# A change to a kernel

A Trainium2 kernel in raw Bass. Each change is traced through the code before it is run; then its result is given, and at the end why.

## The inputs

From the reference program:

~~~python
D_MODEL = 1024
BATCH = 1
SEQ = 256
DEPTH = 1
HEAD_DIM = 64
N_HEADS_DSA = 8
N_HEADS_MOBA = 8
N_IDX_HEADS = 4
IDX_DIM = 64
DSA_TOPK = 256
MOBA_BLOCK = 256
MOBA_TOPK = 3
N_BUCKETS = 32
MAX_DISTANCE = 128
D_FF = 2816
Q_BLOCK = 128
MOBA_Q_CHUNK = 32
EPS = 1e-6
W_DSA = N_HEADS_DSA * HEAD_DIM
W_MOBA = N_HEADS_MOBA * HEAD_DIM
W_IDX_Q = N_IDX_HEADS * IDX_DIM
SPLIT_SIZES = (W_DSA, W_DSA, W_DSA, W_MOBA, W_MOBA, W_MOBA, W_IDX_Q, IDX_DIM, N_IDX_HEADS, 2 * D_MODEL)
SPLIT_POINTS = tuple(int(v) for v in np.cumsum(SPLIT_SIZES)[:-1])
D_IN = int(sum(SPLIT_SIZES))
N_HEADS = 8
V_DIM = 2 * HEAD_DIM
QK_WIDTH = N_HEADS * 2 * HEAD_DIM
ATTN_WIDTH = N_HEADS * V_DIM
LRU_WIDTH = D_MODEL
LRU_BLOCKS = 8
LRU_BLOCK = LRU_WIDTH // LRU_BLOCKS
CONV_WIDTH = 4
LRU_C = 8.0
D_FF_2 = 4 * D_MODEL
IN_WIDTH = 3 * QK_WIDTH // 2 * 0 + QK_WIDTH + QK_WIDTH + ATTN_WIDTH + 2 * LRU_WIDTH + 2 * D_MODEL
_drawn_inputs = setup_inputs
def setup_inputs(seed=0):
    out = dict(first_inputs(seed))
    for name, value in second_inputs(seed + 1).items():
        if name != "x":
            out[name + "_2"] = value
    return out
def setup_inputs(seed=0):
    import zlib
    import numpy as np
    out = dict(_drawn_inputs(seed))
    spreads = {}
    factors = {'ffn1_norm': 3.417,
     'mix_norm': 3.237,
     'b_gate': 4.936,
     'q_norm_dsa': 8.0,
     'k_norm_dsa': 8.0,
     'q_norm_moba': 8.0,
     'k_norm_moba': 8.0,
     'ffn2_norm': 6.012,
     'rel_bias': 3.342,
     'q_norm_g_2': 9.947,
     'k_norm_g_2': 10.338,
     'lambda_q1_2': 8.0,
     'lambda_k1_2': 7.015,
     'lambda_q2_2': 200.0,
     'subln_g_2': 26.92,
     'b_rg_a_2': 200.0,
     'b_rg_x_2': 200.0,
     'lambda_k2_2': 64.0,
     'conv_w_2': 32.592,
     'conv_b_2': 64.0,
     'w_rg_a_2': 64.0,
     'w_rg_x_2': 64.0,
     'lru_lambda_2': 64.0,
     'w_proj_rnn_2': 29.904,
     'norm_mlp_g_2': 8.0,
     'rel_bias_2': 2.867}
    for name, (base, spread) in spreads.items():
        noise = np.random.default_rng([zlib.crc32(name.encode()), seed]).standard_normal(out[name].shape)
        drawn = base * np.exp(spread * noise) if base else spread * noise
        out[name] = __import__('jax').numpy.asarray(drawn.astype(out[name].dtype))
    for name, factor in factors.items():
        out[name] = (out[name] * factor).astype(out[name].dtype)
    return out
~~~

## The kernel

This version passes the check below. Parts that the changes do not touch are left out, as marked.

~~~python
import math
from contextlib import ExitStack
import numpy as np
import concourse.bass as bass
from concourse import mybir
F32 = mybir.dt.float32
F32R = mybir.dt.float32r
U16 = mybir.dt.uint16
ACT = mybir.ActivationFunctionType
ALU = mybir.AluOpType
AX = mybir.AxisListType
P = 128
SEQ = 256
# ... lines 14 to 16 left out
W = 512
# ... lines 18 to 21 left out
NH = 8
# ... lines 23 to 27 left out
GU = 256
# ... lines 29 to 31 left out
SPAN = 3 * P
# ... lines 33 to 96 left out
LOADED = [n for n, kind in enumerate(KINDS) if kind not in OPERAND]
PAIR_AT = [(stage, i) for stage, pairs in enumerate(FIRST_PAIRS + (PAIRS,)) for i in pairs]
# ... lines 99 to 121 left out
M1_STEP = [21 + k for k in range(2 * NH)]
M1_LOGITS = {p: [k for k, q in enumerate(M1_STEP) if max(q - (k == 1), 0) == p] for p in range(M1_STEP[-1] + 1)}
# ... lines 124 to 137 left out
def at(seq, p):
    return seq.index(p) if p in seq else -1
def blocks(seq, p):
    return range(4 * seq.index(p), 4 * seq.index(p) + 4)
def half_of(seq, p):
    return slice(4 * seq.index(p), 4 * seq.index(p) + 4)
# ... lines 144 to 220 left out
def program(nc, a, out):
    ctx = ExitStack()
    with ctx:
# ... lines 224 to 242 left out
        sums = small[:, 56:88]
        inv = small[:, 88:120]
# ... lines 245 to 275 left out
        with scope() as s:
            bias_m = sb("bias_m", [P, NH, SEQ], F32, s)
            bias_a = sb("bias_a", [P, NH, SPAN], F32, s)
# ... lines 279 to 285 left out
            l1 = sb("l1", [P, 4, SPAN], F32, s)
            pt1 = sb("pt1", [P, 4, SPAN], F32, s)
# ... lines 288 to 295 left out
            with scope() as s2:
                idx = sb("idx", [P, NT, 448], F32, s2)
                idxt = sb("idxt", [P, 3, SEQ], F32, s2)
                score = sb("score", [P, SPAN], F32, s2)
                relus = sb("relus", [P, SPAN], F32, s2)
# ... lines 301 to 303 left out
        with scope() as s:
# ... lines 305 to 311 left out
            with scope() as s2:
# ... lines 313 to 316 left out
                l2 = sb("l2", [P, 2, 3, SPAN], F32, s2)
                pt2 = sb("pt2", [P, 2, SPAN], F32, s2)
# ... lines 319 to 365 left out
        S = bank[2:4]
# ... lines 367 to 407 left out
        dve_step = sem("dve_step")
# ... lines 409 to 427 left out
        h_p = sem("h_p")
        m_n = sem("m_n")
# ... lines 430 to 498 left out
        def _(sp_eng):
# ... lines 500 to 681 left out
            def quarter(k):
                t, h = BY_COLUMNS[k]
                cut = slice(h * W, (h + 1) * W)
                sp_eng.dma_start(resid[:, t, cut], x_view[:, t, cut]).then_inc(x_in[k], 16)
# ... lines 686 to 709 left out
            for j, name in enumerate(("conv_w_2", "conv_b_2", "b_rg_a_2", "b_rg_x_2", "lru_lambda_2")):
# ... lines 711 to 717 left out
            for j, name in enumerate(("mix_norm", "ffn2_norm", "norm_mix_g_2", "norm_mlp_g_2")):
# ... lines 719 to 721 left out
            for j, name in enumerate(("q_norm_dsa", "k_norm_dsa", "q_norm_moba", "k_norm_moba",
# ... lines 723 to 733 left out
            for c, (first, width, _) in enumerate(IN1):
# ... lines 735 to 745 left out
                if c == 3:
                    sp_eng.dma_start(bias_a[:, :, 0:SEQ], skewed(0, SEQ)).then_inc(bias_a_in, 16)
                    sp_eng.dma_start(bias_a[:, :, SEQ:SPAN], skewed(0, P)).then_inc(bias_a_in, 16)
# ... lines 749 to 777 left out
            for c, (first, _) in enumerate(IN2):
# ... lines 779 to 791 left out
                if c == 4:
                    for j, name in enumerate(("w_rg_a_2", "w_rg_x_2")):
# ... lines 794 to 832 left out
            for k, (t, first, width) in enumerate(((0, 0, W), (0, W, W), (1, 0, W), (1, W, W // 2),
# ... lines 834 to 839 left out
        def _(pool):
            steps = [0]
            def step(ins):
                steps[0] += 1
                ins.then_inc(pool_step, 1)
                pool.wait_ge(pool_step, steps[0])
            step(nc.gpsimd.memset(ident[:, :], 0.0))
            step(nc.gpsimd.affine_select(out=ident[:, :], in_=ident[:, :], compare_op=ALU.not_equal, fill=1.0,
# ... lines 848 to 855 left out
            def head_rstd(var_sem, rstd_sem, m, first):
                pool.wait_ge(var_sem, m + 1)
                s = slice(8 * (first + m), 8 * (first + m) + 8)
# ... lines 859 to 865 left out
            view = score[:, P:SPAN].rearrange("p (b j) -> p b j", b=2)
# ... lines 867 to 884 left out
            for b in range(8):
                pool.wait_ge(k_trev, 6 if b < 4 else 8)
                for tap in range(TAPS):
# ... lines 888 to 892 left out
                    else:
                        step(nc.gpsimd.tensor_scalar(rg[:, b, :], src, w, 0.0, ALU.mult, ALU.add))
                        ins = nc.gpsimd.tensor_tensor(xc[:, b, :], xc[:, b, :], rg[:, b, :], ALU.add)
                        if tap < TAPS - 1:
                            step(ins)
# ... lines 898 to 914 left out
        def _(act):
            done_by_act = {}
            def step(ins, signal=None):
                signal = act_step if signal is None else signal
                done_by_act[signal] = done_by_act.get(signal, 0) + 1
                ins.then_inc(signal, 1)
                act.wait_ge(signal, done_by_act[signal])
# ... lines 922 to 938 left out
            def split_hi_part(n, part):
# ... lines 940 to 943 left out
                cut = slice(2 * part, 2 * part + 2)
                ins = nc.scalar.activation(hi[s][:, cut, :], raw[r % RING][:, cut, :], ACT.Copy)
# ... lines 946 to 952 left out
            def turned_hi(r, k, dst, gains=None):
                t, b = ROUNDS[r][k]
                act.wait_ge(n_xt, 4 * r + k + 1)
                for j in range(4):
                    if gains is None and j > 0:
                        break
                    kt = slice(4 * b, 4 * b + 4) if gains is None else slice(4 * b + j, 4 * b + j + 1)
# ... lines 960 to 984 left out
            def sum_hi(stage, m):
                act.wait_ge(pairs.s_made, 5 * stage + (3, 5, 4, 6)[m - 1] - 1)
                cut = slice(4 * (m - 1), 4 * m)
                nc.scalar.activation(sums_h[stage][:, cut, :], x_block[m], ACT.Copy).then_inc(pairs.s_hi, 1)
# ... lines 989 to 1016 left out
            def ffn_planes(f, i, t):
# ... lines 1018 to 1020 left out
                cut = slice(i % 2 * GU, i % 2 * GU + GU)
                nc.scalar.activation(halves[:, t, :].rearrange("p (s c) -> p s c", s=2),
                                     hid[:, t, cut].bitcast(U16).rearrange("p (c s) -> p s c", s=2),
# ... lines 1024 to 1241 left out
            def plain_planes(i, t):
# ... lines 1243 to 1245 left out
                step(nc.scalar.activation(hid[:, t, :], (G, X)[i % 2][t][:, :], ACT.Relu, scale=rstd_x[:, t:t + 1]),
                     last.acted)
                step(nc.scalar.activation(hid[:, t, :], hid[:, t, :], ACT.Square))
# ... lines 1249 to 1251 left out
            def square(j, k):
                c = (c11, c21, c22, c12)[k]
                rstd = rstd_x[:, 0:1] if k in (0, 3) else rstd_x[:, 1:2]
                if k == 1:
                    act.wait_ge(used, pair_unit(j, "p4") + 1)
                    step(nc.scalar.activation(c, G[0][:, :], ACT.Relu, scale=rstd), last.acted)
                else:
                    act.wait_ge(pairs.added, 3 * j + (1, 0, 2, 3)[k])
                    step(nc.scalar.activation(c, c, ACT.Relu, scale=rstd))
                step(nc.scalar.activation(c, c, ACT.Square))
# ... lines 1262 to 1339 left out
            def half_squares(k):
                t, h = BY_COLUMNS[k]
                act.wait_ge(x_in[k], 16)
                cut = slice(h * W, (h + 1) * W)
                ins = nc.scalar.activation(xn[:, t, cut], resid[:, t, cut], ACT.Square,
                                           accum_out=(ss_left if h == 0 else ss_x)[:, t:t + 1])
                ins.then_inc(n_left if h == 0 else n_sq, 1)
            def second_hi(part):
# ... lines 1348 to 1352 left out
                cut = slice(2 * part, 2 * part + 2)
                ins = nc.scalar.activation(hi[2][:, cut, :], raw[2][:, cut, :], ACT.Copy)
# ... lines 1355 to 1380 left out
            for p in range(4 * len(IN1)):
# ... lines 1382 to 1390 left out
                if key is not None:
# ... lines 1392 to 1395 left out
                    if kk == "idx":
                        nc.scalar.activation(idxt[:, :, tt * P:(tt + 1) * P],
                                             X[0][:, 0:SPAN].rearrange("p (k c) -> p k c", c=P),
# ... lines 1399 to 1419 left out
                if M1_DOTS <= p < M1_DOTS + NIDX:
# ... lines 1421 to 1424 left out
                    nc.scalar.activation(relus[:, :], S[h % 2][:, 0:SPAN], ACT.Relu,
                                         scale=HD ** -0.5 * NIDX ** -0.5).then_inc(m_relu, 1)
                k = at(M1_STEP, p - 3)
                if k >= 0:
# ... lines 1429 to 1431 left out
                    nc.scalar.activation(pt1[:, k % 4, :], PT[:, 0:SPAN], ACT.Copy).then_inc(m_ptc, 1)
                if u == 1 and kind != "g":
# ... lines 1434 to 1439 left out
                    if kind == "idx":
                        step(nc.scalar.activation(idx[:, t, 0:320], G[t][:, 0:320], ACT.Copy, scale=rstd))
                        step(nc.scalar.activation(idx[:, t, 320:384], G[t][:, 256:320], ACT.Copy, scale=rstd))
# ... lines 1443 to 1460 left out
                k = at(M1_STEP, p - 1)
                if k >= 0:
                    act.wait_ge(h_l, k + 1)
                    for q, s in enumerate((slice(0, SEQ), slice(SEQ, SPAN))):
                        e = nc.scalar.activation(l1[:, k % 4, s], l1[:, k % 4, s], ACT.Exp,
                                                 bias=nmax[:, 2 * k + q:2 * k + q + 1],
                                                 accum_out=sums[:, 2 * k + q:2 * k + q + 1])
                    e.then_inc(h_p, 1)
                j = at(M1_OUT, p)
# ... lines 1470 to 1497 left out
            for p in range(4 * len(IN2)):
# ... lines 1499 to 1502 left out
                if p == 0:
                    for j, name in enumerate(("lambda_q1_2", "lambda_k1_2", "lambda_q2_2", "lambda_k2_2")):
# ... lines 1505 to 1512 left out
                if p == 8:
                    act.wait_ge(k_lamsum, 1)
                    nc.scalar.activation(lam[:, 2:4], lam[:, 0:2], ACT.Exp).then_inc(k_lamexp, 1)
                    step(nc.scalar.activation(sp[:, 0, :], cols[:, C_LAM:C_LAM + 8], ACT.Abs))
                    nc.scalar.activation(sp[:, 1, :], sp[:, 0, :], ACT.Exp, scale=-1.0).then_inc(k_spexp, 1)
                key = key_at(M2_T, p)
                if key is not None and key[0] in (1, 4):
# ... lines 1520 to 1524 left out
                    rows = slice(tt * P, (tt + 1) * P)
                    nc.scalar.activation(k_2[:, 4 * (cc // 3):4 * (cc // 3) + 4, rows], view, ACT.Copy,
                                         scale=cols[:, C_GAIN + 5:C_GAIN + 6]).then_inc(k_trev, 1)
                for h in range(NH):
                    if M2_STEP[2 * h + 1] + 4 == p:
# ... lines 1530 to 1532 left out
                        nc.scalar.activation(pt2[:, h % 2, :], PT[:, 0:SPAN], ACT.Copy).then_inc(k_ptc, 1)
                    if M2_STEP[2 * h + 1] + 5 == p:
                        act.wait_ge(k_pv, h + 1)
                        for tt, o in ((1, O[h % 2][:, P:SEQ]), (0, O[h % 2][:, 0:P])):
                            ins = nc.scalar.activation(xn[:, tt, h * P:(h + 1) * P], o, ACT.Copy,
                                                       scale=inv[:, 4 * h + 1 - tt:4 * h + 2 - tt])
# ... lines 1539 to 1567 left out
                k = at(M2_STEP, p - 1)
                if k >= 0:
                    h, half = k // 2, k % 2
                    act.wait_ge(h_l, 2 * NH + k + 1)
                    for q, s in enumerate((slice(0, SEQ), slice(SEQ, SPAN))):
                        e = nc.scalar.activation(l2[:, half, h % 3, s], l2[:, half, h % 3, s], ACT.Exp,
                                                 bias=nmax[:, 2 * k + q:2 * k + q + 1],
                                                 accum_out=sums[:, 2 * k + q:2 * k + q + 1])
                    e.then_inc(h_p, 1)
# ... lines 1577 to 1584 left out
                m = at(M2_OUT_T, p)
# ... lines 1586 to 1590 left out
                if M2_RI <= p < M2_RI + 8:
                    b = p - M2_RI
                    act.wait_ge(k_ri, b + 1)
                    step(nc.scalar.activation(rg[:, b, :], S[b % 2][:, 0:SEQ], ACT.Sigmoid,
# ... lines 1595 to 1620 left out
            def recurrence_hi(half):
                act.wait_ge(k_rnn, 4 * half + 4)
                act.wait_ge(used, U_P2)
                b = slice(4 * half, 4 * half + 4)
# ... lines 1625 to 1643 left out
        def _(dve):
            steps = [0]
            def step(ins):
                steps[0] += 1
                ins.then_inc(dve_step, 1)
                dve.wait_ge(dve_step, steps[0])
# ... lines 1650 to 1660 left out
            def split_lo_part(n, part, width=W, by_halves=False):
# ... lines 1662 to 1666 left out
                cut = slice(2 * part, 2 * part + 2)
                ins = nc.vector.tensor_tensor(lo[s][:, cut, 0:width], raw[slot(n) % RING][:, cut, 0:width],
                                              hi[s][:, cut, 0:width].bitcast(F32), ALU.subtract)
# ... lines 1670 to 1675 left out
            def turned_lo(r, k, dst_hi, dst, gains=None):
                t, b = ROUNDS[r][k]
                rows = slice(t * P, (t + 1) * P)
                dve.wait_ge(n_xh, 4 * r + k + 1)
                if gains is None:
                    kt = slice(4 * b, 4 * b + 4)
# ... lines 1682 to 1715 left out
            def x_sums(f, first, past):
# ... lines 1717 to 1719 left out
                for count, (dst, left, right, op) in enumerate((
# ... lines 1721 to 1731 left out
            def sum_lo(stage, m):
                dve.wait_ge(pairs.s_hi, 4 * stage + (1, 3, 2, 4)[m - 1])
                cut = slice(4 * (m - 1), 4 * m)
                nc.vector.tensor_tensor(sums_l[stage][:, cut, :], x_block[m], sums_h[stage][:, cut, :].bitcast(F32),
# ... lines 1736 to 1742 left out
            def ffn_hidden(f, i, t):
# ... lines 1744 to 1747 left out
                cut = slice(i % 2 * GU, i % 2 * GU + GU)
                nc.vector.scalar_tensor_tensor(hid[:, t, cut], src[:, GU:2 * GU], rstd_x[:, t:t + 1],
# ... lines 1750 to 2061 left out
            def logits(bank_, dst, bias, k, done):
                for q, (s, b) in enumerate(((slice(0, SEQ), bias[0]), (slice(SEQ, SPAN), bias[1]))):
# ... lines 2064 to 2069 left out
            def gated(q, t, gates, y0, ev, units, per):
# ... lines 2071 to 2079 left out
                else:
                    g = gates[:, t, c * W:(c + 1) * W]
                    step(nc.vector.tensor_tensor(g, src[:, :], g, ALU.mult))
# ... lines 2083 to 2097 left out
                split_lo(base + 2)
                variance(j, 0)
                norm_lo(j, 3)
                variance(j, 1)
            dve.wait_ge(gain0_tr, 1)
            nc.vector.tensor_copy(gain0[:, :], bank[2][:, 0:KT]).then_inc(gain0_done, 1)
            def slot_lo(n, j):
                if j < 3:
                    dve.wait_ge(first_hi, 3 * n + j + 1)
                else:
                    dve.wait_ge(hi_done, n + 1)
                ins = nc.vector.tensor_tensor(lo[n][:, j, :], raw[n][:, j, :], hi[n][:, j, :].bitcast(F32),
                                              ALU.subtract)
                ins.then_inc(first_lo if j < 3 else lo_done, 1)
            def first_turned_lo(k, j):
                t, b = BY_COLUMNS[k]
                if k == 0 and j < 3:
                    dve.wait_ge(first_xh, 1 + j)
                else:
                    dve.wait_ge(n_xh, k + 1)
                kt, rows = 4 * b + j, slice(t * P, (t + 1) * P)
                ins = nc.vector.scalar_tensor_tensor(xl[:, kt, rows], first_bank(k, j)[:, j * P:(j + 1) * P],
                                                     gain0[:, kt:kt + 1], xh[:, kt, rows].bitcast(F32),
                                                     ALU.mult, ALU.subtract)
                ins.then_inc(first_xl if j < 3 else n_xl, 1)
            def first_variance(t):
                dve.wait_ge(n_sq, t + 1)
                nc.vector.scalar_tensor_tensor(var_x[:, t:t + 1], ss_x[:, t:t + 1], 1.0 / D, var_left[:, t:t + 1],
                                               ALU.mult, ALU.add).then_inc(n_var, 1)
            def second_lo(part):
                if part == 0:
                    dve.wait_ge(first_hi, 7)
                else:
                    dve.wait_ge(hi_done, 3)
                cut = slice(2 * part, 2 * part + 2)
                ins = nc.vector.tensor_tensor(lo[2][:, cut, :], raw[2][:, cut, :], hi[2][:, cut, :].bitcast(F32),
                                              ALU.subtract)
                ins.then_inc(first_lo if part == 0 else lo_done, 1)
            first_turned_lo(0, 0)
            slot_lo(0, 0)
            for j in range(1, 4):
                first_turned_lo(0, j)
            for j in range(1, 4):
                slot_lo(0, j)
            for j in range(4):
                first_turned_lo(1, j)
            slot_lo(1, 0)
            for j in range(4):
                first_turned_lo(2, j)
            for j in range(1, 4):
                slot_lo(1, j)
            dve.wait_ge(n_left, 2)
            step(nc.vector.tensor_scalar(var_left, ss_left, 1.0 / D, EPS, ALU.mult, ALU.add))
            for j in range(4):
                first_turned_lo(3, j)
            second_lo(0)
            first_variance(0)
            def constants():
                dve.wait_ge(f_mm, 1)
                step(nc.vector.tensor_copy(cols[:, :], DB[1][0][:, 0:C_ROWS]))
                nc.vector.tensor_copy(ftab[:, 0:SEQ], DB[1][0][0:24, C_ROWS:C_ROWS + SEQ]).then_inc(ftab_done, 1)
                for g, scale in ((C_GAIN, HD ** -0.5), (C_GAIN + 2, HD ** -0.5), (C_GAIN + 4, HD ** -0.5),
                                 (C_SUB, 1.0 - LAMBDA_INIT)):
                    nc.vector.tensor_scalar(cols[:, g:g + 1], cols[:, g:g + 1], scale, None,
                                            ALU.mult).then_inc(cols_done, 1)
                dve.wait_ge(cols_done, 4)
                g = C_GAIN + 2
                nc.vector.tensor_tensor(cols[:, g:g + 1], cols[:, g:g + 1], cols[:, g + 1:g + 2],
                                        ALU.mult).then_inc(cols_done, 1)
                g = C_GAIN + 4
                nc.vector.tensor_tensor(cols[:, g + 1:g + 2], cols[:, g:g + 1], cols[:, g + 1:g + 2],
                                        ALU.mult).then_inc(cols_done, 1)
            ffn(ffns[0], width_of, constants)
            def head_sums(m, red, var, per, groups, col):
                sums_ = ss_q[:, col:col + groups]
                nc.vector.tensor_reduce(sums_, sq.rearrange("p (h c) -> p h c", c=per), AX.X, ALU.add).then_inc(red, 1)
                dve.wait_ge(red, m + 1)
                return nc.vector.tensor_scalar(sums_, sums_, 1.0 / per, EPS, ALU.mult, ALU.add)
            def head_scale(m, t, qn, rstd):
                dve.wait_ge(rstd, m + 1)
# ... lines 2178 to 2183 stand in the diff
                n = U_M1 + p // 2
                if M1_DOTS <= p < M1_DOTS + NIDX:
                    h = p - M1_DOTS
                    dve.wait_ge(m_relu, h + 1)
                    for s, tt in ((slice(0, SEQ), 1), (slice(SEQ, SPAN), 0)):
                        w = idx[:, tt, 384 + h:385 + h]
                        if h == 0:
                            ins = nc.vector.tensor_scalar(score[:, s], relus[:, s], w, None, ALU.mult)
                        else:
                            ins = nc.vector.scalar_tensor_tensor(score[:, s], relus[:, s], w, score[:, s],
                                                                 ALU.mult, ALU.add)
                        ins.then_inc(m_acc, 1)
                    dve.wait_ge(m_acc, 2 * h + 2)
                for k in M1_LOGITS.get(p, ()):
                    dve.wait_ge(h_s, k + 1)
                    if k >= 4:
                        dve.wait_ge(m_pt, k - 3)
                    if k == 0:
                        dve.wait_ge(bias_m_in, 16)
                    if k >= NH:
                        dve.wait_ge(m_masked, k - NH + 1)
                    h = k % NH
                    bias = ((bias_m[:, h, :], bias_m[:, h, P:SEQ]) if k < NH
                            else (bias_a[:, h, 0:SEQ], bias_a[:, h, SEQ:SPAN]))
                    logits(S[k % 2], l1[:, k % 4, :], bias, k, h_l)
                k = at(M1_STEP, p - 2)
                if k >= 0:
                    dve.wait_ge(h_p, k + 1)
                    step(nc.vector.reciprocal(inv[:, 2 * k:2 * k + 2], sums[:, 2 * k:2 * k + 2]))
                    for q, cut in enumerate((slice(0, SEQ), slice(SEQ, SPAN))):
# ... lines 2214 to 2219 stand in the diff
                    m = 2 * (1, 2, 4, 5).index(c) + t
                    dve.wait_ge(m_sq, m + 1)
                    head_sums(m, m_red, m_var, HD, 8, 8 * m).then_inc(m_var, 1)
                if u == 1 and kind == "g":
                    if c == 7 and t == 0:
                        dve.wait_ge(bgate_in, 16)
                    if t == 0:
                        dve.wait_ge(m_g0, c + 1)
                    else:
                        dve.wait_ge(used, n + 1)
                    col = IN1[c][0] - 3396
                    bg = xn[:, :, :].rearrange("p t c -> p (t c)")[:, col:col + W]
                    nc.vector.scalar_tensor_tensor(gates1[:, t, col:col + W], G[t][:, :], rstd_x[:, t:t + 1], bg,
                                                   ALU.mult, ALU.add).then_inc(m_gadd, 1)
                if M1_TOPK <= p < M1_TOPK + TOPK // 8:
                    if p == M1_TOPK:
                        dve.wait_ge(m_causal, 1)
                    nc.vector.max(top_a, score[:, 0:SEQ])
                    step(nc.vector.max(top_b, score[:, SEQ:SPAN]))
                    nc.vector.match_replace(score[:, 0:SEQ], top_a, score[:, 0:SEQ], TAKEN)
                    step(nc.vector.match_replace(score[:, SEQ:SPAN], top_b, score[:, SEQ:SPAN], TAKEN))
                if p == M1_TOPK + TOPK // 8:
                    step(nc.vector.tensor_scalar(score[:, :], score[:, :], (FILL + TAKEN) / 2, NEG,
                                                 ALU.is_gt, ALU.mult))
                h = at(M1_MASK, p)
                if h >= 0:
                    if h == 0:
                        dve.wait_ge(bias_a_in, 32)
                    nc.vector.tensor_tensor(bias_a[:, h, :], bias_a[:, h, :], score[:, :], ALU.add).then_inc(m_masked, 1)
                j = at(M1_OUT, p)
                if j >= 0:
                    dve.wait_ge(m_oh, j + 1)
                    hi_, lo_ = (mth, mtl) if j < 2 else (ath, atl)
                    cut = slice(2 * (j % 2), 2 * (j % 2) + 2)
                    nc.vector.tensor_tensor(lo_[:, cut, :], O[j % 2][:, :].rearrange("p (k c) -> p k c", c=SEQ),
# ... lines 2255 to 2260 stand in the diff
                dve.wait_ge(m_sig, 1 if q < 2 else 2)
                gates = gates1[:, :, D:2 * D] if q < 2 else gates1[:, :, 0:D]
                for t in range(NT):
                    gated(q, t, gates, b_y0, b_ev, U_B1, 1)
                if q == 2:
                    turned_lo(2, 0, xh, xl)
                    turned_lo(2, 1, xh, xl)
                if q < 3:
                    split_lo(U_B1 + q + 3)
            turned_lo(2, 2, xh, xl)
            turned_lo(2, 3, xh, xl)
            for q in range(3, 6):
                split_lo(U_B1 + q + 3)
                if q == 4:
                    add_out(0, 0, b_y0, U_B1 + 4)
                    add_out(0, 1, b_y0, U_B1 + 4)
            last_columns(2, b_y0, U_B1 + 4, U_F2)
            ffn(ffns[1])
            for p in range(4 * len(IN2)):
                c, u, t = p // 4, p // 2 % 2, p % 2
                kind = IN2[c][1]
                n = U_M2 + p // 2
                if p == 6:
                    dve.wait_ge(lam_in, 64)
                    for j in range(2):
                        ins = nc.vector.tensor_tensor_reduce(pt2[:, 1, j * HD:(j + 1) * HD], lamv[:, 2 * j, :],
                                                             lamv[:, 2 * j + 1, :], 1.0, 0.0, ALU.mult, ALU.add,
                                                             lam[:, j:j + 1])
                    ins.then_inc(k_lamsum, 1)
                if p == 9:
                    dve.wait_ge(k_lamexp, 1)
                    step(nc.vector.tensor_tensor(lam[:, 4:5], lam[:, 3:4], lam[:, 2:3], ALU.subtract))
                    step(nc.vector.tensor_scalar(lam[:, 4:5], lam[:, 4:5], -LAMBDA_INIT, None, ALU.add))
                    dve.wait_ge(k_spexp, 1)
                    e, s, z, y = sp[:, 1, :], sp[:, 0, :], sp[:, 4, :], sp[:, 5, :]
                    step(nc.vector.tensor_scalar(s, e, 2.0, None, ALU.add))
                    step(nc.vector.reciprocal(s, s))
                    step(nc.vector.tensor_tensor(s, s, e, ALU.mult))
                    step(nc.vector.tensor_tensor(z, s, s, ALU.mult))
                    step(nc.vector.tensor_scalar(y, z, 1.0 / 19, None, ALU.mult))
                    for k in range(8, 0, -1):
                        step(nc.vector.scalar_tensor_tensor(y, y, 1.0 / (2 * k + 1), z, ALU.add, ALU.mult))
                    step(nc.vector.scalar_tensor_tensor(y, y, 1.0, s, ALU.add, ALU.mult))
                    step(nc.vector.tensor_scalar(s, cols[:, C_LAM:C_LAM + 8], -1.0, 0.0, ALU.mult, ALU.max))
                    step(nc.vector.scalar_tensor_tensor(y, y, 2.0, s, ALU.mult, ALU.add))
                    nc.vector.tensor_scalar(sp[:, 2, :], y, -LRU_C, None, ALU.mult)
                    nc.vector.tensor_scalar(sp[:, 3, :], y, LRU_C, None, ALU.mult)
                k = at(M2_STEP, p)
                if k >= 0:
                    h, half = k // 2, k % 2
                    dve.wait_ge(h_s, 2 * NH + k + 1)
                    if h >= 3:
                        dve.wait_ge(k_pt, h - 2)
                    if k == 0:
                        dve.wait_ge(bias_2_in, 16)
                    logits(S[k % 2], l2[:, half, h % 3, :], (bias_2[:, h, :], bias_2[:, h, P:SEQ]), k, h_l)
                for h in range(NH):
                    if M2_STEP[2 * h + 1] + 2 == p:
                        dve.wait_ge(h_p, 2 * NH + 2 * h + 2)
                        cut = slice(4 * h % 32, 4 * h % 32 + 4)
                        step(nc.vector.reciprocal(inv[:, cut], sums[:, cut]))
                        c1 = inv[:, 4 * h + 2:4 * h + 4]
                        step(nc.vector.scalar_tensor_tensor(c1, c1, lam[:, 4:5], sums[:, 4 * h:4 * h + 2],
                                                            ALU.mult, ALU.mult))
                        for q, s in enumerate((slice(0, SEQ), slice(SEQ, SPAN))):
                            zero = l2[:, 0, h % 3, s]
                            ins = nc.vector.scalar_tensor_tensor(zero, l2[:, 1, h % 3, s],
                                                                 inv[:, 4 * h + 2 + q:4 * h + 3 + q],
                                                                 zero, ALU.mult, ALU.add)
                        ins.then_inc(k_comb, 1)
                if u == 1 and kind in ("q", "k"):
                    m = 2 * (0, 1, 3, 4).index(c) + t
                    dve.wait_ge(k_sq, m + 1)
                    head_sums(m, k_red, k_var, HD, 8, 8 * m).then_inc(k_var, 1)
                if p >= 1 and (p - 1) // 4 in (0, 1, 3, 4) and (p - 1) // 2 % 2 == 1:
                    head_scale(2 * (0, 1, 3, 4).index((p - 1) // 4) + (p - 1) % 2, (p - 1) % 2, k_qn, k_rstd)
                if u == 1 and kind == "gn":
                    if t == 0:
                        dve.wait_ge(k_g0, c + 1)
                    else:
# ... lines 2341 to 2355 left out
                m = at(M2_OUT_T, p)
                if m >= 0:
                    dve.wait_ge(k_oh, m + 1)
                    cut = (slice(4 * (m % 2), 4 * (m % 2) + 4), slice(m // 2 * P, (m // 2 + 1) * P))
                    nc.vector.scalar_tensor_tensor(otl[:, cut[0], cut[1]],
                                                   X[1][:, :].rearrange("p (k c) -> p k c", c=P),
                                                   cols[:, C_SUB:C_SUB + 1], oth[:, cut[0], cut[1]].bitcast(F32),
# ... lines 2363 to 2382 left out
                if p in M2_MULT:
                    b = slice(2 * M2_MULT.index(p), 2 * M2_MULT.index(p) + 2)
                    dve.wait_ge(k_decay, M2_MULT.index(p) // 2 + 1)
                    dve.wait_ge(k_ix, 8)
                    step(nc.vector.tensor_tensor(xc[:, b, :], rg[:, b, :], rg[:, b, :], ALU.mult))
# ... lines 2388 to 2399 left out
            def recurrence_lo(half):
                b = slice(4 * half, 4 * half + 4)
# ... lines 2402 to 2441 left out
        def _(pe):
            def use(n):
                pe.wait_ge(lo_done, n + 1)
            def portion(n, t, dst, st_hi, st_lo, kt0, first, last, width=W, behind_first=None, onto=False):
                rows = slice(t * P, (t + 1) * P)
# ... lines 2447 to 2500 left out
            def very_first(f):
                for k, (t, u) in enumerate(BY_COLUMNS):
# ... lines 2503 to 2581 left out
            def ffn_down(f, i):
# ... lines 2583 to 2589 left out
                for t in range(NT):
                    rows = slice(t * P, (t + 1) * P)
# ... lines 2592 to 2665 left out
            def last_down(i, b):
# ... lines 2667 to 2671 left out
                for t in range(NT):
                    rows = slice(t * P, (t + 1) * P)
                    full, left, right = slice(0, W), slice(0, W // 2), slice(W // 2, W)
# ... lines 2675 to 2682 left out
                    for k, h, cut in order:
                        kt = 4 * (i % 2) + 2 * b + k
                        sh, sl = last_hh[:, kt, rows], last_hl[:, kt, rows]
                        wh, wl = hi[s][:, 2 * k + h, cut], lo[s][:, 2 * k + h, cut]
                        aside = cut == right
                        begin = i == 0 and b == 0 and k == 0 or aside and k == 0
                        end = final and k == 1
                        dst = X[0][:, left] if aside else DB[t][h][:, cut]
# ... lines 2691 to 2693 left out
                        if end and ((t, h) != (1, 1) or cut == left):
# ... lines 2695 to 2714 left out
            def pair_scores(qt, qb, kt, kb, done):
                upper, lower = slice(0, HD), slice(HD, 2 * HD)
                nc.tensor.matmul(S[0][:, 0:SEQ], qt[upper, qb, P:SEQ], kt[upper, kb, :], start=True, stop=True)
                nc.tensor.matmul(S[1][:, 0:SEQ], qt[lower, qb, P:SEQ], kt[lower, kb, :], start=True, stop=True)
                nc.tensor.matmul(S[0][:, SEQ:SPAN], qt[upper, qb, 0:P], kt[upper, kb, 0:P],
                                 start=True, stop=True).then_inc(done, 1)
                nc.tensor.matmul(S[1][:, SEQ:SPAN], qt[lower, qb, 0:P], kt[lower, kb, 0:P],
                                 start=True, stop=True).then_inc(done, 1)
            def pair_values(v, k):
# ... lines 2724 to 2726 left out
                whole, late = slice(first, first + SEQ), slice(first + P, first + SEQ)
                left, right = slice(h * HD, h * HD + HD), slice(h * HD + HD, h * HD + 2 * HD)
# ... lines 2729 to 2731 left out
                nc.tensor.matmul(o[0:HD, late], v[:, 1, left], one[:, SEQ:SPAN],
                                 start=False, stop=True).then_inc(m_pv, 1)
                nc.tensor.matmul(o[HD:P, late], v[:, 1, right], two[:, SEQ:SPAN],
# ... lines 2735 to 2743 left out
            for p in range(4 * len(IN1)):
# ... lines 2745 to 2790 left out
                k = at(M1_STEP, p)
# ... lines 2792 to 2802 left out
                k = at(M1_STEP, p - 5)
# ... lines 2804 to 2812 left out
                k = at(M1_STEP, p - 3)
                if k >= 0:
                    pe.wait_ge(m_n, k + 1)
                    if k >= 1:
                        pe.wait_ge(m_ptc, k)
                    for j, b in enumerate((2, 0, 1)):
                        ins = nc.tensor.transpose(PT[:, j * P:(j + 1) * P], l1[:, k % 4, b * P:(b + 1) * P],
# ... lines 2820 to 2857 left out
            for p in range(4 * len(IN2)):
# ... lines 2859 to 2888 left out
                k = at(M2_STEP, p)
# ... lines 2890 to 2901 left out
                for h in range(NH):
# ... lines 2903 to 2910 left out
                    if M2_STEP[2 * h + 1] + 5 == p:
# ... lines 2912 to 2918 left out
                        cut = slice(h * P, (h + 1) * P)
                        o = O[h % 2]
                        nc.tensor.matmul(o[:, P:SEQ], pt2[:, h % 2, 0:P], v2[:, 0, cut], start=True, stop=False)
                        nc.tensor.matmul(o[:, P:SEQ], pt2[:, h % 2, P:SEQ], v2[:, 1, cut], start=False, stop=True)
                        nc.tensor.matmul(o[:, 0:P], pt2[:, h % 2, SEQ:SPAN], v2[:, 0, cut],
# ... lines 2924 to 2936 left out
                m = at(M2_OUT_T, p)
# ... lines 2938 to 2992 left out
~~~

## The check

Each version is built for the chip and then run in the instruction-level simulator with its race detector on. The run must end, and the outputs must be finite and agree with the reference within bounds. A version can fail by a data race, a semaphore race, a deadlock, NaN or inf, wrong values, a read of memory that it has not written, or a refusal by the build. The simulator fills memory that was never written with NaN and refuses most reads of bytes that still belong to an earlier tile. The race detector takes semaphore waits and drains, with what follows from them, as order. Queue order serves between TensorE's matmuls and transposes, except in the row-tile case below; on another engine it does not order a compute instruction's write after an earlier compute instruction's read, whatever the distance. It also counts as data races, when nothing orders them, two engines on one PSUM bank and 32-partition quadrant, reads included; two matmuls from different row tiles of one tiling mode into one bank and quadrant; and two Pool instructions in which different Q7 cores both read or both write the same 16 partitions, the cores being counted from each operand's start partition. A wait on an engine's compute instruction covers its earlier compute instructions. Most reads of SBUF or PSUM bytes last written under another tensor's name are refused, padding included.

## Change 1, to the kernel above

~~~diff
--- before.py
+++ after.py
@@ -2178,6 +2178,13 @@
                 rows = hid[:, t, :].rearrange("p (h c) -> p h c", c=HD)
                 r = rstd_q[:, 8 * m:8 * m + 8].unsqueeze(2).to_broadcast([P, 8, HD])
                 nc.vector.tensor_tensor(rows, rows, r, ALU.mult).then_inc(qn, 1)
+            def normalise(k):
+                dve.wait_ge(h_p, k + 1)
+                step(nc.vector.reciprocal(inv[:, 2 * k:2 * k + 2], sums[:, 2 * k:2 * k + 2]))
+                for q, cut in enumerate((slice(0, SEQ), slice(SEQ, SPAN))):
+                    ins = nc.vector.tensor_scalar(l1[:, k % 4, cut], l1[:, k % 4, cut],
+                                                  inv[:, 2 * k + q:2 * k + q + 1], None, ALU.mult)
+                ins.then_inc(m_n, 1)
             for p in range(4 * len(IN1)):
                 c, u, t = p // 4, p // 2 % 2, p % 2
                 kind = IN1[c][2]
@@ -2214,6 +2221,9 @@
                         ins = nc.vector.tensor_scalar(l1[:, k % 4, cut], l1[:, k % 4, cut],
                                                       inv[:, 2 * k + q:2 * k + q + 1], None, ALU.mult)
                     ins.then_inc(m_n, 1)
+                k = at(M1_STEP, p - 2)
+                if k >= 1:
+                    normalise(k)
                 if p >= 1 and (p - 1) // 4 in (1, 2, 4, 5) and (p - 1) // 2 % 2 == 1:
                     head_scale(2 * (1, 2, 4, 5).index((p - 1) // 4) + (p - 1) % 2, (p - 1) % 2, m_qn, m_rstd)
                 if u == 1 and kind in "qk":
@@ -2255,6 +2265,8 @@
                                             hi_[:, cut, :].bitcast(F32), ALU.subtract).then_inc(m_ol, 1)
                 if p == 2:
                     variance(1, 1)
+                if p == M1_STEP[0] + 1:
+                    normalise(0)
                 mixing_split(split_lo_half, U_M1, p)
             split_lo_half(U_B1 + 2, 1)
             for q in range(4):
~~~

### Trace

1. The hunks, in order.
   - Hunk 1 adds `normalise(k)` on the Vector queue: it waits on `h_p`, writes two columns of `inv` from `sums`, scales `l1[:, k % 4, :]` in place and increments `m_n`.
   - Hunk 2 adds `if k >= 1: normalise(k)` with `k = at(M1_STEP, p - 2)`, directly after the existing normalising block.
   - Hunk 3 adds `normalise(0)` at `p == M1_STEP[0] + 1`, before `mixing_split`.
   - No buffer, bank or tag is added.

2. Operands and names. `inv` is `small[:, 88:120]`, and for k = 15 the columns are `inv[:, 30:32]`, within 32. `l1` is `[P, 4, SPAN]` F32 in SBUF and the scalar is a `[P, 1]` slice, as in the existing block. `h_p`, `m_n`, `inv` and `sums` are all declared in the enclosing program. Legality closes here.

3. Does hunk 2 replace the old block or join it? The hunk has no minus lines. The kernel prints `if k >= 0:`, `dve.wait_ge(h_p, k + 1)`, the reciprocal and the `for q, cut` header, and the diff's context keeps the `tensor_scalar` and `ins.then_inc(m_n, 1)`. The old block therefore still runs for every k from 0 to 15. Each k is now normalised twice.

4. The trips by hand, with `M1_STEP = [21 + k ...]`:
   - p = 22: hunk 3 runs `normalise(0)`, so `m_n` = 1.
   - p = 23: the old block runs for k = 0, so `m_n` = 2; `normalise` is skipped because k is 0.
   - p = 24: the old block for k = 1 gives 3, then `normalise(1)` gives 4.
   - p = 30 (k = 7): 15, then 16.
   - p = 38 (k = 15): 31, then 32.

5. Can the early `normalise(0)` at p = 22 hang? It needs `h_p` at 1, from ScalarE's exponential at its own p = 22, which waits `act.wait_ge(h_l, k + 1)`, that is `h_l` at 1. `M1_LOGITS` puts k = 0 and k = 1 at p = 21, so Vector issued that producer one trip before. No printed line makes that exponential need later Vector work; some ScalarE lines of this loop are left out. No cycle is shown.

6. Is the second reciprocal ordered after the first scaling? At p = 24, k = 1, the Vector queue holds:
   - `step(reciprocal(inv[:, 2:4], ...))`, waited;
   - `tensor_scalar` on `l1[:, 1, 0:SEQ]`, reading `inv[:, 2:3]`;
   - `tensor_scalar` on `l1[:, 1, SEQ:SPAN]`, reading `inv[:, 3:4]`, incrementing `m_n`;
   - `dve.wait_ge(h_p, 2)`, already met;
   - `reciprocal(inv[:, 2:4], ...)` again.

   The last write follows two reads of the same bytes. Vector waits on neither `m_n` nor a `dve_step` between them, and `h_p` is incremented by ScalarE before those reads. The check states that queue order on this engine does not order a write after an earlier read. The values written are equal, but the access pair is still unordered. This is a data race for every k from 1 to 15, on any schedule.

7. Does the second scaling of `l1` also race with the first? The second reciprocal is inside `step`, and its wait covers the engine's earlier instructions, so both first `tensor_scalar` writes have completed before `normalise` reads and rewrites `l1`. That read-after-write closes on `dve.wait_ge(dve_step, steps[0])`.

8. What does TensorE's `pe.wait_ge(m_n, k + 1)` now mean? For k = 1 it asks for 2, which the old block for k = 0 reaches at p = 23, before any scaling of `l1[:, 1, :]`. For k = 7 it asks for 8, reached by `normalise(3)` at p = 26. The wait no longer covers the scaling it guarded, so the transpose of `l1[:, k % 4, ...]` can overlap Vector's writes. Other TensorE waits are left out, so this second race is strong but not fully shown; the one in step 6 needs none of them.

9. Is there a semaphore race on `m_n`? Every printed increment comes from Vector in one queue, so a count has one printed producer. No finding.

10. Values. Scaling twice by `inv` leaves rows summing to `inv` rather than to 1 when both scalings land before the transpose. The outputs would differ, but only after the detector has met the accesses of step 6.

11. Weighing. The retained block gives certain unordered write-after-read accesses to `inv` from k = 1 on, and probable unordered accesses between Vector and TensorE on `l1`. Wrong values rank behind these, and no hang is indicated. The forecast is a data race, met first around the first M1 steps.

Verdict before the run: it fails with a data race (chance of passing: 2 in 100).

### Result

The version failed with a data race.

~~~text
RaceCondition: Single-core race (core 0)
WRITE(l1) without proper synchronization with prior op READ(l1) which is PE instruction #1163, but this WRITE is only synchronized with PE instructions through #1148.
Prior Instruction I-6148 :  PE Matmult out=[dt.float32@bank7_set+128:[[512, 128], [1, 128]]] in=[dt.float32@ident_set:[[128, 128], [1, 128]], dt.float32@l1_set:[[1536, 128], [1, 128]]] start_tensor_calc=True stop_tensor_calc=True is_transpose=True tile_size=(128, 128) tile_position=(0, 0) 
Current Instruction I-3345 : DVE TensorScalarPtr wait:S[dve_step]>=27 out=[dt.float32@l1_set:[[1536, 128], [1, 256]]] in=[dt.float32@l1_set:[[1536, 128], [1, 256]], dt.float32@small_set+88:[[192, 128], [1, 1]]] op0=AluOpType.mult reverse0=False op1=AluOpType.bypass reverse1=False apply_transpose=False is_tensor_scalar_addr=False is_scalar_tensor_tensor=False is_tensor_tensor_scan=False negate_second_output=False 
~~~

## Trying a fix

Step 3 found the root, the retained block; the pair reported is the k = 0 case, which step 8 did not count. The write is 256 columns at offset 0 of `l1` with scalar `small_set+88`, that is `inv[:, 0:1]`: a scaling of k = 0. The read is PE's transpose of `l1[:, 0, 0:P]`, j = 1 and b = 0. At p = 22 `normalise(0)` raises `m_n` to 1, which satisfies `pe.wait_ge(m_n, 1)`. At p = 23 the retained `if k >= 0:` block scales slot 0 again, with no wait on that transpose. Each k needs one scaling and one `m_n` increment. Dropping the old block supplies that and keeps both new calls; it cures step 6's pair, step 8's counts and step 10's values too.

~~~diff
--- before.py
+++ after.py
@@ -2215,12 +2215,4 @@
                     logits(S[k % 2], l1[:, k % 4, :], bias, k, h_l)
                 k = at(M1_STEP, p - 2)
-                if k >= 0:
-                    dve.wait_ge(h_p, k + 1)
-                    step(nc.vector.reciprocal(inv[:, 2 * k:2 * k + 2], sums[:, 2 * k:2 * k + 2]))
-                    for q, cut in enumerate((slice(0, SEQ), slice(SEQ, SPAN))):
-                        ins = nc.vector.tensor_scalar(l1[:, k % 4, cut], l1[:, k % 4, cut],
-                                                      inv[:, 2 * k + q:2 * k + q + 1], None, ALU.mult)
-                    ins.then_inc(m_n, 1)
-                k = at(M1_STEP, p - 2)
                 if k >= 1:
                     normalise(k)
~~~

With the old block gone, `normalise(0)` runs once at p = 22 and `normalise(k)` once at p = 23 + k for k from 1 to 15. `m_n` is k + 1 after each and ends at 16, so PE's wait again covers the scaling. For k from 1 the order is the original one. The new risk is the k = 0 wait on `h_p` one trip earlier: its `h_l` comes at p = 21, so a cycle through left-out ScalarE or PE lines is unlikely. Chance of passing: 93 in 100.

The patched version passed the check.

The run confirms that the patched version passes, and with it the earlier wait on `h_p` for k = 0, which the forecast could only call unlikely to close a cycle because it rests on left-out lines. The patch cures the fault and gives up no part of the change; both `normalise` calls stay. That it also cures the pair of step 6 and the counts of step 8 follows from the code; no run reported either, and nothing was run on a chip.

## Why change 1 failed

The rule that decides the case is the message's and the check's: a write after another engine's read needs a wait. In the kernel above, the block held the only scaling for each k and came before that k's only `m_n` increment, so no scaling for a k followed the release of its transposes. The patched version has that order again.

A chip could be harmed: the Trainium skill's architecture page calls unsynchronised access to one memory a real hazard, and the early counts may let transposes read unscaled rows (not run, and other TensorE waits are left out).

The trace in hindsight. The decisive step was 3, "The old block therefore still runs for every k from 0 to 15". The pair reported was not the one ranked first, however.

Step 10 is false where it says "only after the detector has met the accesses of step 6". The detector stopped at k = 0, p = 23, on `l1` between Vector and TensorE; step 6 starts at k = 1, p = 24. Step 11 likewise puts the `inv` pair ahead of the `l1` pair, but its forecast of a data race around the first M1 steps held.

Step 4 printed the second k = 0 scaling but no step set it against TensorE's read. Step 7 compared Vector only, and step 8 began at k = 1. Its counts recompute: 2 at p = 23, 8 at p = 26.

Step 5 leaned on left-out ScalarE lines, and the pass of the patched version, which keeps `normalise(0)` at p = 22, bears it out.

To carry over. When a change moves an in-place producer into a helper, check that the old copy is gone. A second run can write the buffer after its consumer was released, and it shifts the count that the consumer's waits rely on.
